# A change to a kernel

A Trainium2 kernel in Tile. Each change is traced through the code before it is run; then its result is given, and at the end why.

## The inputs

From the reference program:

~~~python
D_MODEL = 1024
BATCH = 1
SEQ = 256
DEPTH = 2
EPS = 1e-6
HEAD_DIM = 64
ATTN_PATTERNS = ((128, 1), (512, 4), (2048, 16))
N_ATTN_GROUPS = 3
HEADS_PER_GROUP = 8
N_ATTN_HEADS = N_ATTN_GROUPS * HEADS_PER_GROUP
ATTN_WIDTH = N_ATTN_HEADS * HEAD_DIM
ATTN_OUT_WIDTH = HEADS_PER_GROUP * HEAD_DIM
ROPE_THETA = 10000.0
SSD_WIDTH = 2 * D_MODEL
SSD_HEAD_DIM = 64
SSD_HEADS = SSD_WIDTH // SSD_HEAD_DIM
SSD_GROUPS = 8
SSD_HEADS_PER_GROUP = SSD_HEADS // SSD_GROUPS
SSD_STATE = 128
SSD_CHUNK = 128
SSD_CONV = 4
SSD_XBC_WIDTH = SSD_WIDTH + 2 * SSD_GROUPS * SSD_STATE
LRU_BLOCKS = 16
LRU_BLOCK_WIDTH = 80
LRU_WIDTH = LRU_BLOCKS * LRU_BLOCK_WIDTH
LRU_CONV = 4
LRU_C = 8.0
N_BRANCHES = 3
IN_SPLITS = (ATTN_WIDTH, ATTN_WIDTH, ATTN_WIDTH, SSD_WIDTH, SSD_XBC_WIDTH, SSD_HEADS,
             LRU_WIDTH, LRU_WIDTH, N_BRANCHES * D_MODEL)
IN_COLS = sum(IN_SPLITS)
MOE_GROUPS = 4
EXPERTS_PER_GROUP = 8
N_EXPERTS = MOE_GROUPS * EXPERTS_PER_GROUP
TOP_K = 2
~~~

The reference program's inputs, by name, type and shape:

~~~text
x: float32 [1, 256, 1024]
c: float32 [1, 1024]
positions: int32 [1, 256]
ada_w: float32 [2, 1024, 6144]
ada_b: float32 [2, 6144]
norm1_g: float32 [2, 1024]
norm2_g: float32 [2, 1024]
w_in: float32 [2, 1024, 16416]
ssd_conv_w: float32 [2, 4, 4096]
ssd_conv_b: float32 [2, 4096]
ssd_dt_bias: float32 [2, 32]
ssd_a_log: float32 [2, 32]
ssd_d: float32 [2, 32]
ssd_norm_g: float32 [2, 2048]
lru_conv_w: float32 [2, 4, 1280]
lru_conv_b: float32 [2, 1280]
lru_w_r: float32 [2, 16, 80, 80]
lru_b_r: float32 [2, 1280]
lru_w_i: float32 [2, 16, 80, 80]
lru_b_i: float32 [2, 1280]
lru_lambda: float32 [2, 1280]
w_br_attn: float32 [2, 512, 1024]
w_br_ssd: float32 [2, 2048, 1024]
w_br_lru: float32 [2, 1280, 1024]
w_out: float32 [2, 1024, 1024]
router_wg: float32 [2, 1024, 4]
router_bg: float32 [2, 4]
router_we: float32 [2, 1024, 4, 8]
router_be: float32 [2, 4, 8]
exp_w_gate: float32 [2, 32, 1024, 512]
exp_w_up: float32 [2, 32, 1024, 512]
exp_w_down: float32 [2, 32, 512, 1024]
final_g: float32 [1024]
~~~

## The kernel

This version passes the check below. Parts that the changes do not touch are left out, as marked.

~~~python
import math
from collections import deque
from contextlib import ExitStack
import numpy as np
import concourse.bass as bass
import concourse.tile as tile
from concourse import mybir
F32 = mybir.dt.float32
F32R = mybir.dt.float32r
I32 = mybir.dt.int32
AF = mybir.ActivationFunctionType
OP = mybir.AluOpType
AX = mybir.AxisListType
DEPTH = 2
EPS = 1e-6
NEG = -1e30
CAP = 64
SSD_EVERY = 3
N_PAGES, N_HALF = 41, 10
DENSE, BRANCH, OUT, MOE, MOE_END = (4, 8), (99, 9), (99, 6), (99, 4), (99, 18)
Q0, K0, V0, Z0, X0, DT0, LG0, LX0, MG0 = 0, 1536, 3072, 4608, 6656, 10752, 10784, 12064, 13344
def _chunks():
    ch = []
    def put(kind, i, c0, n=512):
        ch.append((kind, i, [(c0, c0 + n)]))
    b0, c0 = X0 + 2048, X0 + 3072
    for s in range(2):
        put("B", s, b0 + 512 * s)
        put("C", s, c0 + 512 * s)
        put("X", 2 * s, X0 + 1024 * s)
        put("X", 2 * s + 1, X0 + 1024 * s + 512)
    for g in range(3):
        put("v", g, V0 + 512 * g)
    for hp in range(4):
        for kind, base in (("q", Q0), ("k", K0)):
            ch.append((kind, hp, [(base + (8 * g + 2 * hp + j) * 64 + 32 * e, base + (8 * g + 2 * hp + j) * 64 + 32 * e + 32)
                                  for e in range(2) for g in range(3) for j in range(2)]))
    for i in range(4):
        put("z", i, Z0 + 512 * i)
    for n in range(2):
        put("m", (n, 1), MG0 + 1024 + 512 * n)
    put("lx", 0, LX0)
    put("lx", 1, LX0 + 512)
    ch.append(("lxg", 0, [(LX0 + 1024, LX0 + 1280), (LG0, LG0 + 256)]))
    put("lg", 0, LG0 + 256)
    put("lg", 1, LG0 + 768)
    for b in (0, 2):
        for n in range(2):
            put("m", (n, b), MG0 + 1024 * b + 512 * n)
    return ch
CHUNKS = _chunks()
CHUNK_W = [sum(hi - lo for lo, hi in pieces) for _, _, pieces in CHUNKS]
CHUNK_AT = [1024 * sum(CHUNK_W[:i]) for i in range(len(CHUNKS) + 1)]
def _straddles(i):
    return 0 < i < 10 and (128 * i) % 80 != 0
LRU_B = [0]
for _i in range(10):
    LRU_B.append(LRU_B[-1] + (4 if _straddles(_i) else 2))
_COLS = {}
# ... lines 60 to 65 left out
NCOL = _nc
_CONST = {}
# ... lines 68 to 70 left out
    def put(name, a):
        off = sum(p.shape[1] for p in parts)
        _CONST[name] = (off, off + a.shape[1])
        parts.append(np.ascontiguousarray(a, dtype=np.float32))
    le = (i[:, None] <= i[None, :]).astype(np.float32)
# ... lines 76 to 97 left out
CONSTS = _consts()
def bc(ap, shape):
    return ap.to_broadcast(shape)
class Pages:
    def __init__(self, pool, n):
        self.pool, self.n, self.live, self.on_free = pool, n, 0, None
        self.peak = 0
    def get(self, shape, dtype, name):
        assert self.live < self.n, name
        self.live += 1
        self.peak = max(self.peak, self.live)
        return self.pool.tile(shape, dtype, name=name, tag="page")
    def free(self, n=1):
        self.live -= n
        if self.on_free:
            self.on_free()
class Ring:
    def __init__(self, nc, pages, loads):
        self.nc, self.pages, self.loads = nc, pages, deque(loads)
        self.ready = deque()
        self.reserve = 0
        self.ahead = 8
        pages.on_free = self.pump
        self.on = False
    def start(self):
        self.on = True
        self.pump()
    def pump(self):
        while self.on and self.loads and len(self.ready) < self.ahead and self.pages.live < self.pages.n - self.reserve:
            self.issue()
    def issue(self):
        shape, src = self.loads.popleft()
        t = self.pages.get(shape, F32, "w")
        self.nc.sync.dma_start(t, src)
        self.ready.append(t)
    def take(self):
        if not self.ready:
            self.issue()
        t = self.ready.popleft()
        self.pump()
        return t
class Side:
    def __init__(self):
        self.clock, self.threads = 0, []
    def add(self, gen):
        self.threads.append([self.clock, gen])
    def tick(self, most=3):
        self.clock += 1
        n = 0
        for t in list(self.threads):
            if n >= most:
                break
            if t[0] <= self.clock:
                n += 1
                try:
                    t[0] = self.clock + next(t[1])
                except StopIteration:
                    self.threads.remove(t)
    def drain(self, keep=0):
        while len(self.threads) > keep:
            self.tick(99)
def trunk(tc, a, out, dbg=None):
    nc = tc.nc
    ctx = ExitStack()
    with ctx:
        cpool = ctx.enter_context(tc.tile_pool(name="const", bufs=1))
        small = ctx.enter_context(tc.tile_pool(name="small", bufs=1))
        ppool = ctx.enter_context(tc.tile_pool(name="pages", bufs=N_PAGES))
        psum = ctx.enter_context(tc.tile_pool(name="ps", bufs=1, space=bass.MemoryType.PSUM))
        Trunk(tc, nc, a, out, cpool, small, ppool, psum, dbg).run()
class Trunk:
    def __init__(self, tc, nc, a, out, cpool, small, ppool, psum, dbg):
        self.tc, self.nc, self.a, self.out = tc, nc, a, out
        self.cpool, self.small, self.psum = cpool, small, psum
        self.dbg = dbg
        self.pages = Pages(ppool, N_PAGES)
        self.side = Side()
        self.nmain = 0
        self.nsplit = 0
    def dump(self, name, ap):
        if self.dbg and name in self.dbg:
            self.nc.gpsimd.dma_start(self.dbg[name], ap)
    def const(self, name):
        lo, hi = _CONST[name]
        return self.cn[:, lo:hi]
    def col(self, l, name):
        lo, hi = _COLS[name]
        return self.cols[l][:, lo:hi]
    def k(self, shape, name, bufs=2, dtype=F32):
        return self.small.tile(shape, dtype, name=name, tag=name, bufs=bufs)
    def half(self, shape, name, dtype=F32):
        return self.small.tile(shape, dtype, name=name, tag="half", bufs=N_HALF)
    def warm(self, f, after):
        t = self.k([128, 1], "warm", 1)
        self.act(t, after, f, scale=0.0)
    def pm(self):
        t = self.psum.tile([128, 512], F32, name="pm", tag="pm", bufs=4)
        return t
    def ps(self):
        t = self.psum.tile([128, 512], F32, name="pside", tag="pside", bufs=4)
        return t
    def mm(self, o, l, r, start=True, stop=True):
        self.nc.tensor.matmul(o, l, r, start=start, stop=stop, skip_group_check=True)
    def mm3(self, o, lh, ll, rh, rl, start, stop):
        self.mm(o, lh, rh, start, False)
        self.mm(o, lh, rl, False, False)
        self.mm(o, ll, rh, False, stop)
    def tr(self, o, i):
        self.nc.tensor.transpose(o, i, self.ident)
    def act(self, o, i, f, **kw):
        self.nc.scalar.activation(out=o, in_=i, func=f, **kw)
    def copy(self, o, i):
        self.nc.scalar.activation(out=o, in_=i, func=AF.Copy)
    def tt(self, o, x, y, op):
        self.nc.vector.tensor_tensor(out=o, in0=x, in1=y, op=op)
    def ts(self, o, x, s1, op0, s2=None, op1=None):
        if op1 is None:
            self.nc.vector.tensor_scalar(o, x, s1, None, op0=op0)
        else:
            self.nc.vector.tensor_scalar(o, x, s1, s2, op0=op0, op1=op1)
    def stt(self, o, x, s, y, op0, op1):
        self.nc.vector.scalar_tensor_tensor(out=o, in0=x, scalar=s, in1=y, op0=op0, op1=op1)
    def rmax(self, o, x):
        self.nc.vector.tensor_reduce(out=o, in_=x, axis=AX.X, op=OP.max)
    def rsum(self, o, x):
        self.nc.vector.tensor_reduce(out=o, in_=x, axis=AX.X, op=OP.add)
    def split_act(self, hi, lo, src, n=None):
        self.copy(hi, src)
        self.tt(lo, src, hi.bitcast(F32), OP.subtract)
    def run(self):
        nc, a = self.nc, self.a
        self.cn = self.cpool.tile([128, CONSTS.shape[1]], F32, name="cn")
        self.cols = [self.cpool.tile([128, NCOL], F32, name=f"cols{l}") for l in range(DEPTH)]
        self.rows = [self.cpool.tile([128, 100], F32, name=f"rows{l}") for l in range(DEPTH)]
        self.x = [self.pages.get([128, 1024], F32, f"x{b}") for b in range(2)]
        cT = self.cpool.tile([128, 8], F32, name="cT")
        pos = self.cpool.tile([128, 2], I32, name="pos")
# ... lines 235 to 238 left out
        nc.scalar.dma_start(self.cn, a["consts"])
        nc.gpsimd.dma_start(pos, a["positions"])
        nc.gpsimd.dma_start(self.rows[0], a["rows"][0])
        nc.gpsimd.dma_start(self.cols[1], a["cols"][1])
        nc.gpsimd.dma_start(self.rows[1], a["rows"][1])
        self.ident = self.const("ident")
        self.eps = self.cpool.tile([128, 1], F32, name="eps")
        nc.vector.memset(self.eps, EPS)
        self.ler = self.cpool.tile([128, 128], F32R, name="ler")
        self.gtr = self.cpool.tile([128, 128], F32R, name="gtr")
        self.acol = [self.cpool.tile([128, 32], F32, name=f"acol{l}") for l in range(DEPTH)]
        ca = self.k([128, 8], "ca", 1)
        self.act(ca, cT, AF.Silu)
        self.c32 = self.cpool.tile([128, 8, 32], F32, name="c32")
        nc.vector.tensor_copy(self.c32, bc(ca[:, :, None], [128, 8, 32]))
        jobs = self.jobs = [self.layer_jobs(l) for l in range(DEPTH)]
        loads = []
        for l in range(DEPTH):
            for phase in jobs[l]:
                for j in phase:
                    loads += j.loads
            loads += self.expert_loads(l)
        self.ring = Ring(nc, self.pages, loads)
        self.norm_claim(True)
        self.ring.reserve, self.ring.ahead = 6, 99
        self.ring.start()
        self.pos_in = pos
        for l in range(DEPTH):
            self.layer(l, jobs[l])
        self.final()
    def rope_tables(self, pos):
        nc = self.nc
        pf = self.k([128, 2], "pf", 1)
        nc.vector.tensor_copy(pf, pos)
        self.cos = self.cpool.tile([128, 2, 32], F32, name="cos")
        self.sin = self.cpool.tile([128, 2, 32], F32, name="sin")
        self.nsin = self.cpool.tile([128, 2, 32], F32, name="nsin")
        ang = self.k([128, 2, 32], "ang", 1)
        kk = self.k([128, 2, 32], "angk", 1)
        for b in range(2):
            self.ts(ang[:, b], self.const("freq"), pf[:, b:b + 1], OP.mult)
        big = 12582912.0
        self.ts(kk, ang, 1.0 / (2 * math.pi), OP.mult, big, OP.add)
        self.ts(kk, kk, big, OP.subtract)
        c1 = 6.28125
        c2 = 0.0019350051879882812
        c3 = 2 * math.pi - c1 - c2
        for c in (c1, c2, c3):
            self.stt(ang, kk, -c, ang, OP.mult, OP.add)
        self.ts(ang, ang, math.pi - 1e-6, OP.min, -(math.pi - 1e-6), OP.max)
        self.act(self.sin, ang, AF.Sin)
        self.stt(kk, ang, -1.0, ang, OP.mult, OP.max)
        self.ts(kk, kk, -1.0, OP.mult, math.pi / 2, OP.add)
        self.act(self.cos, kk, AF.Sin)
        self.ts(self.nsin, self.sin, -1.0, OP.mult)
    def ada_job(self, l, n, kind, i):
        return Job(self, "ada", [([128, 2, 512], self.a["ada_w"][l, n, q]) for q in range(4)], (l, n, kind, i))
    def ada_finish(self, job):
# ... lines 297 to 311 left out
        for t in range(4):
            self.mm(p[:, t:t + 1], co[:, t * 128:(t + 1) * 128], sel)
        o = self.acol[l][:, i:i + 4]
        bias = {0: "bsc1", 8: "bsh1", 16: "bsc2", 24: "bsh2"}[i - i % 8]
        b = self.col(l, bias)[:, i % 8:i % 8 + 4]
        self.tt(o, p[:, 0:4], b, OP.add)
        if i < 8 or 16 <= i < 24:
            g = self.col(l, "n1" if i < 8 else "n2")[:, i % 8:i % 8 + 4]
            self.stt(o, o, 1.0, g, OP.add, OP.mult)
    def rstd(self, o, ss, n):
        self.act(o, ss, AF.Sqrt, scale=1.0 / n, bias=self.eps)
        self.nc.vector.reciprocal(o, o)
    def norm(self, b, junk):
        ss = self.k([128, 2], "ss", 4)
        for n in range(2):
            sl = slice(512 * n, 512 * n + 512)
            self.act(junk[:, sl], self.x[b][:, sl], AF.Square, accum_out=ss[:, n:n + 1])
            if n == 0:
                self.ts(ss[:, 0:1], ss[:, 0:1], 1.0 / 1024, OP.mult, EPS, OP.add)
        r = self.k([128, 1], "rs", 4)
        self.act(r, ss[:, 1:2], AF.Sqrt, scale=1.0 / 1024, bias=ss[:, 0:1])
        self.nc.vector.reciprocal(r, r)
        return r
    def norm_claim(self, split):
        self.xn = [self.pages.get([128, 1024], F32, "xn") for b in range(2)]
        self.hT = [self.pages.get([128, 4, 256], F32, "hT") for h in range(2)]
        if split:
            self.hh = [self.pages.get([128, 4, 256], F32R, "hh") for h in range(2)]
            self.hl = [self.pages.get([128, 4, 256], F32R, "hl") for h in range(2)]
    def normed(self):
        for b in range(2):
            r = self.norm(b, self.xn[b])
            self.ts(self.xn[b], self.x[b], r, OP.mult)
        return r
    def norm_T(self, l, which, split, then=None):
        gs = self.acol[l][:, 16 * which:16 * which + 8]
        sh = self.acol[l][:, 16 * which + 8:16 * which + 16]
        for kp in range(4):
            p = self.ps().rearrange("p (k t) -> p k t", k=2)
            for k in range(2):
                kc = 2 * kp + k
                for b in range(2):
                    self.tr(p[:, k, b * 128:(b + 1) * 128], self.xn[b][:, kc * 128:(kc + 1) * 128])
            for k in range(2):
                kc = 2 * kp + k
                o = self.hT[kc // 4][:, kc % 4]
                if k:
                    self.act(o, p[:, k], AF.Identity, scale=gs[:, kc:kc + 1], bias=sh[:, kc:kc + 1])
                else:
                    self.ts(o, p[:, k], gs[:, kc:kc + 1], OP.mult, sh[:, kc:kc + 1], OP.add)
            if split:
                h, s = kp // 2, slice(2 * (kp % 2), 2 * (kp % 2) + 2)
                self.split_act(self.hh[h][:, s], self.hl[h][:, s], self.hT[h][:, s])
            if then:
                then(kp)
    def layer_jobs(self, l):
        a = self.a
        pre = []
        if l == 0:
            for i, n in ((0, 2), (4, 3), (8, 0), (12, 1)):
                pre.append(self.ada_job(0, n, "c", i))
        main = []
        extra = [self.ada_job(l, n, "c", i) for i, n in ((16, 8), (20, 9), (24, 6), (28, 7))]
        if l == 0:
            extra += [self.ada_job(1, n, "c", i) for i, n in ((0, 2), (4, 3), (8, 0), (12, 1))]
        gates = [self.ada_job(l, n, "g", i) for i, n in ((0, 4), (1, 5), (2, 10), (3, 11))]
        for ci, (kind, i, _) in enumerate(CHUNKS):
            w = CHUNK_W[ci]
            at = a["w_in"][l:l + 1, CHUNK_AT[ci]:CHUNK_AT[ci + 1]].rearrange("o (q p k n) -> (o q) p k n", q=4, p=128, k=2)
            main.append(Job(self, "tok" if kind in "qkvm" else "feat", [([128, 2, w], at[q]) for q in range(4)], (l, kind, i), w))
            if ci == 0:
                main.append(Job(self, "dt", [([128, 8, 32], a["w_dt"][l])], (l,)))
            if kind == "m":
                n, b = i
                lo, hi = {1: (0, 8), 0: (8, 10), 2: (10, 15)}[b]
                main.append(Job(self, "branch", [([128, 2, 512], a["w_br"][l, n, q]) for q in range(lo, hi)], (l, n, b)))
            if kind == "lg" and i == 1:
                main.append(Job(self, "lru", [([128, LRU_B[2 * q + 2] - LRU_B[2 * q], 128],
                                               a["lru_w"][l][:, LRU_B[2 * q]:LRU_B[2 * q + 2]]) for q in range(5)], (l,)))
            if ci >= 1 and extra:
                main.append(extra.pop(0))
            if kind in ("lx", "lxg", "lg") and gates:
                main.append(gates.pop(0))
        assert not extra and not gates
        loads = []
        for h in range(2):
            for n in range(2):
                loads += [([128, 2, 512], a["w_out"][l, n, 2 * h + q]) for q in range(2)]
        main.append(Job(self, "out", loads, (l,)))
        return [pre, main]
    def layer(self, l, phases):
        self.l = l
        if l == 0:
            self.gate = {}
            self.begin(phases[0])
            self.normed()
            self.rope_tables(self.pos_in)
            self.nc.vector.tensor_copy(self.ler, self.const("le"))
            self.nc.vector.tensor_copy(self.gtr, self.const("gt"))
            self.go_on()
            self.begin(phases[1])
        else:
            self.normed()
        self.layer_start(l)
        self.wr = self.k([128, 8, 36], "wr", 1)
        self.nc.gpsimd.dma_start(self.wr, self.a["w_router"][l])
        self.ring.ahead, self.ring.reserve = DENSE
        self.norm_T(l, 0, True)
        self.dump(f"hT{l}", self.hT[0])
        self.pages.free(4)
        self.go_on()
        self.dump(f"x1_{l}", self.x[0])
        self.moe(l)
        self.dump(f"x2_{l}", self.x[0])
    LEAD = 4
    def begin(self, jobs):
        self.seq = [(j, q) for j in jobs for q in range(len(j.loads))]
        self.split_to = 0
        self.prepare_to(self.LEAD)
    def prepare_to(self, n):
        while self.split_to < min(n, len(self.seq)):
            j, q = self.seq[self.split_to]
            j.prepare(q)
            self.split_to += 1
    def go_on(self):
        pend = None
        for i, (j, q) in enumerate(self.seq):
            if q == 0 and j.kind == "tok" and j.arg[1] == "m" and j.arg[2][1] != 1:
                self.ring.ahead, self.ring.reserve = BRANCH
            if j.kind == "out":
                self.ring.ahead, self.ring.reserve = OUT
                if q == 0:
                    self.norm_claim(False)
            self.prepare_to(i + self.LEAD + 1)
            j.product(q)
            if pend is not None:
                pend.finish()
                pend = None
            if q == len(j.loads) - 1:
                pend = j
            self.side.tick()
        if pend is not None:
            pend.finish()
        self.side.drain()
    def softplus(self, o, x, n):
        u = self.k([128, n], "sp_u", 1)
        s = self.k([128, n], "sp_s", 1)
        q = self.k([128, n], "sp_q", 1)
        p = self.k([128, n], "sp_p", 1)
        self.stt(u, x, -1.0, x, OP.mult, OP.max)
        self.act(u, u, AF.Exp, scale=-1.0)
        self.ts(s, u, 2.0, OP.add)
        self.nc.vector.reciprocal(s, s)
        self.tt(s, s, u, OP.mult)
        self.tt(q, s, s, OP.mult)
        self.ts(p, q, 1.0 / 17, OP.mult)
        for c in (15, 13, 11, 9, 7, 5, 3):
            self.stt(p, p, 1.0 / c, q, OP.add, OP.mult)
# ... lines 470 to 472 left out
    def layer_start(self, l):
        self.xbc, self.yT, self.merged, self.rot = {}, {}, {}, {}
        self.lx, self.lg, self.vt = {}, {}, {}
        self.attn_left = 4
        self.ssd_left = 8
        self.dt = None
    def dt_start(self, l, bank):
        t = self.half([128, 256], "dtT")
        self.copy(t, bank[:, 0:256])
        self.side.add(self.dt_part(l, t))
    def dt_part(self, l, dT):
# ... lines 484 to 488 left out
        rows = self.rows[l]
# ... lines 490 to 500 left out
        av = self.av = self.k([128, 2, 32], "av", 2)
# ... lines 502 to 507 left out
        p = self.ps()
        self.mm(p[:, 0:32], self.const("gt"), av[:, 0])
        self.dec = self.k([128, 32], "dec", 2)
        self.act(self.dec, p[:, 0:32], AF.Exp)
        self.dump(f"dt{l}", dt)
        self.dt = dt
    def chunk_done(self, job):
        l, kind, i = job.arg
        B = job.banks
        if kind in ("B", "C", "X"):
# ... lines 518 to 522 left out
            self.act(page, page, AF.Silu)
            self.xbc[kind, i] = page
            if kind == "X" and i % 2:
                s = i // 2
                self.side.add(self.ssd_groups(l, range(4 * s, 4 * s + 4)))
        elif kind in ("q", "k"):
            self.rot[kind, i] = [self.rope(B[b], b) for b in range(2)]
            if kind == "k":
                self.side.add(self.attn_pair(l, i))
        elif kind == "v":
            v = self.pages.get([128, 2, 512], F32, "v")
            for b in range(2):
                self.copy(v[:, b], B[b])
            self.vt[i] = v
        elif kind in ("lx", "lxg", "lg"):
            for t in range(4):
                src = B[t // 2][:, (t % 2) * 256:(t % 2) * 256 + 256]
                if kind == "lx" or (kind == "lxg" and t < 2):
                    ti = 4 * i + t if kind == "lx" else 8 + t
                    if ti % 4 == 0:
                        self.lx[ti // 4] = self.third(ti // 4, "lx")
                    self.conv(self.lx[ti // 4][:, ti % 4], src, self.col(l, "lcw")[:, ti * 4:ti * 4 + 4],
                              self.col(l, "lcb")[:, ti:ti + 1])
                else:
                    ti = t - 2 if kind == "lxg" else 2 + 4 * i + t
                    if ti % 4 == 0:
                        self.lg[ti // 4] = self.third(ti // 4, "lg")
                    self.copy(self.lg[ti // 4][:, ti % 4], src)
        elif kind == "z":
            z = self.pages.get([128, 4, 256], F32, "z")
            for t in range(2):
                self.copy(z[:, 2 * t:2 * t + 2], B[t])
            if i == 0:
                self.zT = ([], [])
# ... lines 557 to 563 left out
    def conv(self, o, src, w, b):
        self.act(o, src, AF.Identity, scale=w[:, 3:4], bias=b)
        for s in (1, 2, 3):
            self.stt(o[:, s:], src[:, :256 - s], w[:, 3 - s:4 - s], o[:, s:], OP.mult, OP.add)
    def rope(self, src, b):
        o = self.half([128, 6, 2, 32], "rot")
        t = self.half([128, 6, 2, 32], "rott")
        s4 = src[:, 0:384].rearrange("p (e h f) -> p e h f", e=2, h=6)
        self.tt(o.rearrange("p h e f -> p e h f"), s4, bc(self.cos[:, b][:, None, None, :], [128, 2, 6, 32]), OP.mult)
        self.tt(t[:, :, 0], s4[:, 1], bc(self.nsin[:, b][:, None, :], [128, 6, 32]), OP.mult)
        self.tt(t[:, :, 1], s4[:, 0], bc(self.sin[:, b][:, None, :], [128, 6, 32]), OP.mult)
        self.tt(o, o, t, OP.add)
        return o
    def attn_pair(self, l, hp):
        T = {}
# ... lines 579 to 600 left out
        for gs in ((0, 1), (2,)):
# ... lines 602 to 613 left out
        P = [[Pa[:, j], Pb[j]] for j in range(2)]
# ... lines 615 to 624 left out
        py = self.ps()
# ... lines 626 to 643 left out
        hi, lo = self.rot[0]
# ... lines 645 to 649 left out
    def ssd_groups(self, l, groups):
        yield 1
        while self.dt is None:
            yield 1
        for g in groups:
            self.ssd_group(l, g)
            yield SSD_EVERY
        self.pages.free(2)
    def ssd_group(self, l, g):
        Bt = self.xbc["B", g // 4][:, g % 4]
        Ct = self.xbc["C", g // 4][:, g % 4]
        X = self.xbc["X", g // 2]
        xo = 2 * (g % 2)
        hs = slice(4 * g, 4 * g + 4)
        le = bc(self.const("le")[:, None, :], [128, 4, 128])
        L = self.pages.get([128, 2, 4, 128], F32, "L")
        for c in range(2):
            R = self.pages.get([128, 2, 4, 128], F32R, "R")
# ... lines 668 to 683 left out
        D = self.pages.get([128, 1024], F32, "D")
        xd = D[:, 0:512].rearrange("p (c h d) -> p c h d", c=2, h=4)
        x0 = D[:, 512:768].rearrange("p (h d) -> p h d", h=4)
        E = D[:, 768:1024].rearrange("p (j t) -> p j t", j=2)
# ... lines 688 to 721 left out
        hi = self.pages.get([128, 4, 256], F32R, "yzh")
        lo = self.pages.get([128, 4, 256], F32R, "yzl")
# ... lines 724 to 742 left out
    def third(self, u, name, dtype=F32):
        return self.pages.get([128, 4, 256], dtype, name) if u < 2 else self.half([128, 2, 256], name, dtype)
# ... lines 745 to 748 left out
        def x(i):
            return self.lx[i // 4][:, i % 4]
        def done(i):
            p = self.lp.pop(i)
            r, ig = self.lr[i // 4][:, i % 4], self.li[i // 4][:, i % 4]
            self.act(r, p[:, 0], AF.Sigmoid, bias=self.col(l, "lbr")[:, i:i + 1])
            self.act(ig, p[:, 1], AF.Sigmoid, bias=self.col(l, "lbi")[:, i:i + 1])
            self.act(self.lt[i // 4][:, i % 4], r, AF.Tanh, scale=self.k8[:, 0, i:i + 1])
            self.tt(ig, ig, x(i), OP.mult)
# ... lines 758 to 805 left out
    def wait(self, b):
        while b not in self.yT:
            self.side.tick(99)
        return self.yT[b]
    def branch_done(self, job):
        l, n, b = job.arg
        B = job.banks
# ... lines 813 to 824 left out
        if b == 2:
# ... lines 826 to 828 left out
            for u in range(2):
                p = self.ps()
                for t in range(2):
                    for bb in range(2):
                        kc = 2 * u + t
                        self.tr(p[:, t * 256 + bb * 128:t * 256 + bb * 128 + 128], mg[:, bb, kc * 128:(kc + 1) * 128])
                p3 = p.rearrange("p (t f) -> p t f", t=2)
                self.split_act(hi[:, 2 * u:2 * u + 2], lo[:, 2 * u:2 * u + 2], p3)
            self.pages.free()
            self.yT[3 + n] = ([hi], [lo])
            if n == 1:
                self.warm(AF.Sqrt, mg[:, 1, 0:1])
                self.pages.free(4)
    def out_done(self, job):
        g = self.gate[job.arg[0], 0]
        for n in range(2):
            for b in range(2):
                t = self.half([128, 512], "ot")
                sl = slice(512 * n, 512 * n + 512)
                self.tt(t, job.banks[2 * n + b], g[:, sl], OP.mult)
                self.tt(self.x[b][:, sl], self.x[b][:, sl], t, OP.add)
        self.pages.free(5)
    def expert_loads(self, l):
        a, out = self.a, []
        for i in range(16):
            for w, nq in (("exp_g", 4), ("exp_u", 4), ("exp_d", 4)):
                for q in range(nq):
                    for e in (2 * i, 2 * i + 1):
                        out.append(([128, 2, 512], a[w][l, e, q]))
        return out
    def logits(self, bank, kp):
        for kc in (2 * kp, 2 * kp + 1):
            for b in range(2):
                self.mm(bank[:, b * 36:b * 36 + 36], self.hT[kc // 4][:, kc % 4, b * 128:(b + 1) * 128], self.wr[:, kc],
                        kc + b == 0, kc == 7)
    def route(self, l, bank):
        nc = self.nc
        lg = bank[:, 0:72].rearrange("p (b e) -> p b e", b=2)
        bias = self.rows[l][:, 64:100][:, None, :]
        gl = self.k([128, 2, 4], "rgl", 1)
        le = self.k([128, 2, 4, 8], "rle", 1)
        self.tt(gl, lg[:, :, 0:4], bc(bias[:, :, 0:4], [128, 2, 4]), OP.add)
        self.tt(le.rearrange("p b g e -> p b (g e)"), lg[:, :, 4:36], bc(bias[:, :, 4:36], [128, 2, 32]), OP.add)
        self.dump(f"lg{l}", le)
        le = le.rearrange("p b g e -> p (b g) e")
        m = self.k([128, 2, 1], "rm", 1)
        oh = self.k([128, 2, 4], "roh", 1)
        eg = self.k([128, 2, 4], "reg", 1)
        pg = self.k([128, 2, 1], "rpg", 1)
        m1 = self.k([128, 8, 1], "rm1", 1)
        m2 = self.k([128, 8, 1], "rm2", 1)
        o1 = self.k([128, 8, 8], "ro1", 1)
        o2 = self.k([128, 8, 8], "ro2", 1)
        lx = self.k([128, 8, 8], "rlx", 1)
        def first_max(o, x, mx, wts, r, n):
            t = self.k([128, r, 1], f"rfm{r}", 2)
            self.rmax(mx, x)
            yield
            self.tt(o, x, bc(mx, [128, r, n]), OP.is_equal)
            yield
            self.tt(o, o, bc(wts[:, None, :], [128, r, n]), OP.mult)
            yield
            self.rmax(t, o)
            yield
            self.tt(o, o, bc(t, [128, r, n]), OP.is_equal)
            yield
        def experts():
            yield from first_max(o1, le, m1, self.const("w8"), 8, 8)
            self.stt(lx, o1, -3e38, le, OP.mult, OP.add)
            yield
            yield from first_max(o2, lx, m2, self.const("w8"), 8, 8)
        def groups():
            yield from first_max(oh, gl, m, self.const("w4"), 2, 4)
            self.tt(eg, gl, bc(m, [128, 2, 4]), OP.subtract)
            yield
            self.act(eg, eg, AF.Exp)
            yield
            self.rsum(pg, eg)
            yield
# ... lines 908 to 913 left out
        A = self.k([128, 2, 4, 8], "rA", 1)
# ... lines 915 to 928 left out
        e4 = e2.rearrange("p (b g) e -> p b (g e)", b=2)
        self.ts(w1, e4, 1.0, OP.add)
        self.tt(w1, w1, bc(pg, [128, 2, 4]), OP.mult)
        nc.vector.reciprocal(w1, w1)
        self.tt(w1, w1, oh, OP.mult)
        self.tt(w2, w1, e4, OP.mult)
        W = self.W = self.k([128, 2, 32], "rW", 1)
        r8 = lambda ap: bc(ap.rearrange("p b g -> p (b g)")[:, :, None], [128, 8, 8])
        self.tt(o1, o1, r8(w1), OP.mult)
        self.tt(o2, o2, r8(w2), OP.mult)
# ... lines 939 to 943 left out
        mf = self.k([128, 1], "rmf", 1)
        def rest():
            self.stt(self.wo, self.pos, float(CAP) + 0.5, W, OP.is_gt, OP.mult)
            self.rmax(mf, p2[:, 64:96])
            nc.vector.tensor_copy(self.most, mf)
        return rest
    def moe(self, l):
        nc, ring, pages = self.nc, self.ring, self.pages
        xn = self.xn
        self.warm(AF.Exp, self.normed())
        bank = self.pm()
        self.norm_T(l, 1, False, lambda kp: self.logits(bank, kp))
        rest = self.route(l, bank)
        pages.free(2)
        acol = self.acol[l]
        gs, sh = acol[:, 16:24], acol[:, 24:32]
        g2 = self.gate[l, 1]
        st = {}
        def gather(i):
            SS = self.half([128, 2, 2, 128], "S")
            S, Sw = SS[:, 0], SS[:, 1]
            at = [(b, e, slice(64 * e, 64 * e + 64), self.pos[:, b, 2 * i + e:2 * i + e + 1]) for b in range(2) for e in range(2)]
            for b, e, sl, pe in at:
                self.ts(S[:, b, sl], self.const("slot"), pe, OP.is_equal)
            for b, e, sl, pe in at:
                self.ts(Sw[:, b, sl], self.const("slot"), pe, OP.is_equal, self.W[:, b, 2 * i + e:2 * i + e + 1], OP.mult)
            xe = pages.get([128, 8, 128], F32, "xe")
            for h in range(2):
                p = self.ps().rearrange("p (k s) -> p k s", k=4)
                for k in range(4):
                    kc = 4 * h + k
                    for b in range(2):
                        self.mm(p[:, k], xn[b][:, kc * 128:(kc + 1) * 128], S[:, b], b == 0, b == 1)
                for k in range(4):
                    kc = 4 * h + k
                    if k % 2:
                        self.act(xe[:, kc], p[:, k], AF.Identity, scale=gs[:, kc:kc + 1], bias=sh[:, kc:kc + 1])
                    else:
                        self.ts(xe[:, kc], p[:, k], gs[:, kc:kc + 1], OP.mult, sh[:, kc:kc + 1], OP.add)
            p = self.ps()
            for b in range(2):
                self.tr(p[:, b * 128:(b + 1) * 128], Sw[:, b])
            SwT = self.half([128, 2, 128], "SwT")
            nc.vector.tensor_copy(SwT.rearrange("p b t -> p (b t)"), p[:, 0:256])
            st[i] = (xe, SwT)
        def up_part(i):
            xe, SwT = st[i]
            pb = []
            for w in range(2):
                p = self.pm()
                for q in range(4):
                    wa, wb = ring.take(), ring.take()
                    for k in range(2):
                        kc = 2 * q + k
                        for e, wt in ((0, wa), (1, wb)):
                            self.mm(p[64 * e:64 * e + 64], xe[:, kc, 64 * e:64 * e + 64], wt[:, k], kc == 0, kc == 7)
                    pages.free(2)
                pb.append(p)
            pages.free()
            av = self.half([128, 512], "ea")
            self.act(av, pb[0], AF.Silu)
            self.tt(av, av, pb[1], OP.mult)
            return av
        def down_part(i, av):
            p = self.ps()
            for k in range(4):
                self.tr(p[:, k * 128:(k + 1) * 128], av[:, k * 128:(k + 1) * 128])
            aT = self.half([128, 4, 128], "eaT")
            self.copy(aT.rearrange("p k s -> p (k s)"), p)
            ye = pages.get([128, 1024], F32, "ye")
            for n in range(2):
                p = self.pm()
                for q in range(2):
                    wa, wb = ring.take(), ring.take()
                    for k in range(2):
                        kc = 2 * q + k
                        for e, wt in ((0, wa), (1, wb)):
                            self.mm(p[64 * e:64 * e + 64], aT[:, kc, 64 * e:64 * e + 64], wt[:, k], kc == 0, kc == 3)
                    pages.free(2)
                sl = slice(512 * n, 512 * n + 512)
                self.tt(ye[:, sl], p, g2[:, sl], OP.mult)
            return ye
        def combine(i, ye):
            SwT = st[i][1]
            for n in range(2):
                for b in range(2):
                    p = self.ps()
                    sl = slice(512 * n, 512 * n + 512)
                    self.mm(p, SwT[:, b], ye[:, sl])
                    self.tt(self.x[b][:, sl], self.x[b][:, sl], p, OP.add)
            pages.free()
        gather(0)
        ring.ahead, ring.reserve = MOE
        ring.pump()
        rest()
        ye = None
        for i in range(16):
            if i == 13:
                ring.ahead, ring.reserve = MOE_END
            av = up_part(i)
            if i == 15:
                self.warm(AF.Sqrt, av[:, 0:1])
            if ye is not None:
                combine(i - 1, ye)
            if i + 1 < 16:
                gather(i + 1)
            if i == 14 and l + 1 < DEPTH:
                keep = self.xn, self.hT
                self.norm_claim(True)
                nxt = self.xn, self.hT
                self.xn, self.hT = keep
            ye = down_part(i, av)
        if l + 1 < DEPTH:
            self.begin(self.jobs[l + 1][1])
        combine(15, ye)
        self.overflow(l, xn)
        pages.free(3)
        if l + 1 < DEPTH:
            self.xn, self.hT = nxt
    def overflow(self, l, xn):
        nc, tc, a = self.nc, self.tc, self.a
        flag = nc.values_load(self.most[0:1, 0:1], min_val=0, max_val=256)
        with tc.If(flag > CAP):
            hT = self.hT = [self.pages.get([128, 4, 256], F32, "hT") for h in range(2)]
            self.norm_T(l, 1, False)
            with tc.For_i(0, 32, 1) as e:
                pw = {}
                for w in ("exp_g", "exp_u"):
                    pw[w] = [self.pm(), self.pm()]
                    for q in range(4):
                        t = self.pages.pool.tile([128, 2, 512], F32, name="ow", tag="page")
                        nc.sync.dma_start(t, a[w][l, bass.ds(e, 1), q].rearrange("o p k n -> (o p) k n"))
                        for k in range(2):
                            kc = 2 * q + k
                            for b in range(2):
                                self.mm(pw[w][b], hT[kc // 4][:, kc % 4, b * 128:(b + 1) * 128], t[:, k], kc == 0, kc == 7)
                aT = []
                for b in range(2):
                    av = self.half([128, 512], "oa")
                    self.act(av, pw["exp_g"][b], AF.Silu)
                    self.tt(av, av, pw["exp_u"][b], OP.mult)
                    p = self.ps()
                    for k in range(4):
                        self.tr(p[:, k * 128:(k + 1) * 128], av[:, k * 128:(k + 1) * 128])
                    t = self.half([128, 4, 128], "oaT")
                    self.copy(t.rearrange("p k s -> p (k s)"), p)
                    aT.append(t)
                for n in range(2):
                    pd = [self.pm(), self.pm()]
                    for q in range(2):
                        t = self.pages.pool.tile([128, 2, 512], F32, name="ow", tag="page")
                        nc.sync.dma_start(t, a["exp_d"][l, bass.ds(e, 1), 2 * n + q].rearrange("o p k n -> (o p) k n"))
                        for k in range(2):
                            kc = 2 * q + k
                            for b in range(2):
                                self.mm(pd[b], aT[b][:, kc], t[:, k], kc == 0, kc == 3)
                    sl = slice(512 * n, 512 * n + 512)
                    for b in range(2):
                        t = self.half([128, 512], "oy")
                        self.tt(t, pd[b], self.gate[l, 1][:, sl], OP.mult)
                        self.stt(self.x[b][:, sl], t, self.wo[:, b, bass.ds(e, 1)], self.x[b][:, sl], OP.mult, OP.add)
            self.pages.free(2)
    def final(self):
        nc = self.nc
        fg = self.pages.get([128, 1024], F32, "fg")
        src = self.a["final_g"]
        nc.gpsimd.dma_start(fg, bass.AP(tensor=src.tensor, offset=src.offset, ap=[[0, 128], [1, 1024]]))
        for b in range(2):
            o = self.pages.get([128, 1024], F32, "o")
            r = self.norm(b, o)
            self.stt(o, self.x[b], r, fg, OP.mult, OP.mult)
            nc.sync.dma_start(self.out[b * 128:(b + 1) * 128], o)
class Job:
    def __init__(self, T, kind, loads, arg, width=512):
        self.T, self.kind, self.loads, self.arg, self.width = T, kind, loads, arg, width
        self.hl = {}
    def prepare(self, q):
        T = self.T
# ... lines 1122 to 1126 left out
        hi = T.pages.get(shape, F32R, "wh")
        lo = T.pages.get(shape, F32R, "wl")
# ... lines 1129 to 1140 left out
        self.hl[q] = (hi, lo)
# ... lines 1142 to 1166 left out
        hi, lo = self.hl.pop(q)
# ... lines 1168 to 1204 left out
    def finish(self):
        T = self.T
        if self.kind in ("lru", "dt"):
            return
        {"ada": T.ada_finish, "tok": T.chunk_done, "feat": T.chunk_done, "branch": T.branch_done,
         "out": T.out_done}[self.kind](self)
def _tiles(w, rows, n):
    lead = w.shape[:-2]
    k = len(lead)
    w = w.reshape(lead + (rows // 256, 2, 128, n, 512))
    return np.ascontiguousarray(w.transpose(tuple(range(k)) + (k + 3, k, k + 2, k + 1, k + 4)))
def lay_out(inp):
    L = DEPTH
    f = {k: np.asarray(v) for k, v in inp.items()}
    def cols(v):
        return v.reshape(L, -1, 128).transpose(0, 2, 1)
# ... lines 1221 to 1240 left out
        at, before = slice(128 * i, 128 * i + 128), slice(128 * i - 128, 128 * i)
# ... lines 1242 to 1268 left out
def kernel(**inputs):
# ... lines 1270 to 1273 left out
    for name, arr in lay_out(inputs).items():
        arrays[f"in_{name}_dram"] = arr
        args[name] = nc.dram_tensor(f"in_{name}_dram", arr.shape, mybir.dt.from_np(arr.dtype), kind="ExternalInput").ap()
    out = nc.dram_tensor("out_0_dram", (256, 1024), F32, kind="ExternalOutput").ap()
# ... lines 1278 to 1282 left out
~~~

## The check

Each version is built for the chip and then run in the instruction-level simulator with its race detector on. The run must end, and the outputs must be finite and agree with the reference within bounds. A version can fail by a data race, a semaphore race, a deadlock, NaN or inf, wrong values, a read of memory that it has not written, or a refusal by the build. The simulator fills memory that was never written with NaN and refuses most reads of bytes that still belong to an earlier tile. Tile gives a tile its slot at its first write; tiles of one tag take their slots in the order in which the code first writes them, while other ready work may be reordered; a deadlock over slots is found when the kernel is built.

## Change 1, to the kernel above

~~~diff
--- before.py
+++ after.py
@@ -1,6 +1,6 @@
 import math
 from collections import deque
-from contextlib import ExitStack
+from contextlib import ExitStack, nullcontext
 import numpy as np
 import concourse.bass as bass
 import concourse.tile as tile
@@ -15,9 +15,9 @@
 EPS = 1e-6
 NEG = -1e30
 CAP = 64
-SSD_EVERY = 3
+SSD_EVERY = 4
 N_PAGES, N_HALF = 41, 10
-DENSE, BRANCH, OUT, MOE, MOE_END = (4, 8), (99, 9), (99, 6), (99, 4), (99, 18)
+DENSE, BRANCH, OUT, MOE, MOE_END = (4, 8), (99, 9), (99, 3), (99, 4), (99, 18)
 Q0, K0, V0, Z0, X0, DT0, LG0, LX0, MG0 = 0, 1536, 3072, 4608, 6656, 10752, 10784, 12064, 13344
 def _chunks():
     ch = []
@@ -174,6 +174,7 @@
         self.side = Side()
         self.nmain = 0
         self.nsplit = 0
+        self.table_op = None
     def dump(self, name, ap):
         if self.dbg and name in self.dbg:
             self.nc.gpsimd.dma_start(self.dbg[name], ap)
@@ -196,8 +197,10 @@
     def ps(self):
         t = self.psum.tile([128, 512], F32, name="pside", tag="pside", bufs=4)
         return t
+    def after(self, ins):
+        return self.tc.issue_after(ins) if ins else nullcontext()
     def mm(self, o, l, r, start=True, stop=True):
-        self.nc.tensor.matmul(o, l, r, start=start, stop=stop, skip_group_check=True)
+        return self.nc.tensor.matmul(o, l, r, start=start, stop=stop, skip_group_check=True)
     def mm3(self, o, lh, ll, rh, rl, start, stop):
         self.mm(o, lh, rh, start, False)
         self.mm(o, lh, rl, False, False)
@@ -205,7 +208,11 @@
     def tr(self, o, i):
         self.nc.tensor.transpose(o, i, self.ident)
     def act(self, o, i, f, **kw):
-        self.nc.scalar.activation(out=o, in_=i, func=f, **kw)
+        if f in (AF.Copy, AF.Identity, AF.Square):
+            self.nc.scalar.activation(out=o, in_=i, func=f, **kw)
+            return
+        with self.after(self.table_op):
+            self.table_op = self.nc.scalar.activation(out=o, in_=i, func=f, **kw).ins
     def copy(self, o, i):
         self.nc.scalar.activation(out=o, in_=i, func=AF.Copy)
     def tt(self, o, x, y, op):
@@ -259,7 +266,7 @@
                     loads += j.loads
             loads += self.expert_loads(l)
         self.ring = Ring(nc, self.pages, loads)
-        self.norm_claim(True)
+        self.dense_claim()
         self.ring.reserve, self.ring.ahead = 6, 99
         self.ring.start()
         self.pos_in = pos
@@ -332,38 +339,67 @@
         self.act(r, ss[:, 1:2], AF.Sqrt, scale=1.0 / 1024, bias=ss[:, 0:1])
         self.nc.vector.reciprocal(r, r)
         return r
-    def norm_claim(self, split):
-        self.xn = [self.pages.get([128, 1024], F32, "xn") for b in range(2)]
-        self.hT = [self.pages.get([128, 4, 256], F32, "hT") for h in range(2)]
-        if split:
-            self.hh = [self.pages.get([128, 4, 256], F32R, "hh") for h in range(2)]
-            self.hl = [self.pages.get([128, 4, 256], F32R, "hl") for h in range(2)]
-    def normed(self):
+    def dense_claim(self):
+        self.hT, self.hh, self.hl = [[self.pages.get([128, 4, 256], d, n) for h in range(2)]
+                                     for n, d in (("hT", F32), ("hh", F32R), ("hl", F32R))]
+    def dense_norm(self, l):
+        self.dg = []
         for b in range(2):
-            r = self.norm(b, self.xn[b])
-            self.ts(self.xn[b], self.x[b], r, OP.mult)
-        return r
-    def norm_T(self, l, which, split, then=None):
-        gs = self.acol[l][:, 16 * which:16 * which + 8]
-        sh = self.acol[l][:, 16 * which + 8:16 * which + 16]
+            d = self.half([128, 128], "dg")
+            self.ts(d, self.ident, self.norm(b, self.hh[b].rearrange("p k t -> p (k t)")), OP.mult)
+            self.dg.append(d)
+    def dense_T(self, l):
         for kp in range(4):
             p = self.ps().rearrange("p (k t) -> p k t", k=2)
             for k in range(2):
                 kc = 2 * kp + k
                 for b in range(2):
-                    self.tr(p[:, k, b * 128:(b + 1) * 128], self.xn[b][:, kc * 128:(kc + 1) * 128])
+                    self.mm(p[:, k, b * 128:(b + 1) * 128], self.x[b][:, kc * 128:(kc + 1) * 128], self.dg[b])
+            h, s = kp // 2, slice(2 * (kp % 2), 2 * (kp % 2) + 2)
+            self.modulate(l, 0, kp, p)
+            self.split_act(self.hh[h][:, s], self.hl[h][:, s], self.hT[h][:, s])
+        self.pages.free(2)
+    def modulate(self, l, which, kp, p):
+        gs = self.acol[l][:, 16 * which:16 * which + 8]
+        sh = self.acol[l][:, 16 * which + 8:16 * which + 16]
+        for k in range(2):
+            kc = 2 * kp + k
+            o = self.hT[kc // 4][:, kc % 4]
+            if k:
+                self.act(o, p[:, k], AF.Identity, scale=gs[:, kc:kc + 1], bias=sh[:, kc:kc + 1])
+            else:
+                self.ts(o, p[:, k], gs[:, kc:kc + 1], OP.mult, sh[:, kc:kc + 1], OP.add)
+    def x_T(self, kp, xn):
+        p = self.ps().rearrange("p (k t) -> p k t", k=2)
+        for k in range(2):
+            kc = 2 * kp + k
+            for b in range(2):
+                self.tr(p[:, k, b * 128:(b + 1) * 128], xn[b][:, kc * 128:(kc + 1) * 128])
+        return p
+    def router_start(self, l):
+        gs, sh = self.acol[l][:, 16:24], self.acol[l][:, 24:32]
+        wr = self.k([128, 8, 36], "wr", 1)
+        self.nc.gpsimd.dma_start(wr, self.a["w_router"][l])
+        yield 1
+        p = self.ps()
+        for kc in range(8):
+            self.mm(p[:, 0:36], bc(sh[:, kc:kc + 1], [128, 128]), wr[:, kc], kc == 0, kc == 7)
+        self.rbias = self.k([128, 36], "rbias", 1)
+        self.tt(self.rbias, p[:, 0:36], self.rows[l][:, 64:100], OP.add)
+        self.tt(wr, wr, bc(gs[:, :, None], [128, 8, 36]), OP.mult)
+        self.wr = wr
+    def logits(self, n):
+        if n == 0:
+            self.lbank = self.pm()
+        for kp in (2 * n, 2 * n + 1):
+            p = self.x_T(kp, self.x)
+            o = self.hT[kp // 2][:, 2 * (kp % 2):2 * (kp % 2) + 2]
+            self.copy(o[:, 0], p[:, 0])
+            self.nc.vector.tensor_copy(o[:, 1], p[:, 1])
             for k in range(2):
                 kc = 2 * kp + k
-                o = self.hT[kc // 4][:, kc % 4]
-                if k:
-                    self.act(o, p[:, k], AF.Identity, scale=gs[:, kc:kc + 1], bias=sh[:, kc:kc + 1])
-                else:
-                    self.ts(o, p[:, k], gs[:, kc:kc + 1], OP.mult, sh[:, kc:kc + 1], OP.add)
-            if split:
-                h, s = kp // 2, slice(2 * (kp % 2), 2 * (kp % 2) + 2)
-                self.split_act(self.hh[h][:, s], self.hl[h][:, s], self.hT[h][:, s])
-            if then:
-                then(kp)
+                for b in range(2):
+                    self.mm(self.lbank[:, b * 36:b * 36 + 36], o[:, k, b * 128:(b + 1) * 128], self.wr[:, kc], kc + b == 0, kc == 7)
     def layer_jobs(self, l):
         a = self.a
         pre = []
@@ -404,21 +440,18 @@
         if l == 0:
             self.gate = {}
             self.begin(phases[0])
-            self.normed()
+            self.dense_norm(l)
             self.rope_tables(self.pos_in)
             self.nc.vector.tensor_copy(self.ler, self.const("le"))
             self.nc.vector.tensor_copy(self.gtr, self.const("gt"))
             self.go_on()
-            self.begin(phases[1])
         else:
-            self.normed()
+            self.dense_norm(l)
+        self.begin(phases[1])
         self.layer_start(l)
-        self.wr = self.k([128, 8, 36], "wr", 1)
-        self.nc.gpsimd.dma_start(self.wr, self.a["w_router"][l])
         self.ring.ahead, self.ring.reserve = DENSE
-        self.norm_T(l, 0, True)
+        self.dense_T(l)
         self.dump(f"hT{l}", self.hT[0])
-        self.pages.free(4)
         self.go_on()
         self.dump(f"x1_{l}", self.x[0])
         self.moe(l)
@@ -441,7 +474,8 @@
             if j.kind == "out":
                 self.ring.ahead, self.ring.reserve = OUT
                 if q == 0:
-                    self.norm_claim(False)
+                    self.xn, self.hT = [[self.pages.get([128, 1024], F32, n).rearrange(r, t=256) for b in range(2)]
+                                        for n, r in (("xn", "p (k t) -> p (k t)"), ("hT", "p (k t) -> p k t"))]
             self.prepare_to(i + self.LEAD + 1)
             j.product(q)
             if pend is not None:
@@ -529,6 +563,8 @@
             self.rot[kind, i] = [self.rope(B[b], b) for b in range(2)]
             if kind == "k":
                 self.side.add(self.attn_pair(l, i))
+                if i == 3:
+                    self.side.add(self.router_start(l))
         elif kind == "v":
             v = self.pages.get([128, 2, 512], F32, "v")
             for b in range(2):
@@ -847,6 +883,7 @@
                 sl = slice(512 * n, 512 * n + 512)
                 self.tt(t, job.banks[2 * n + b], g[:, sl], OP.mult)
                 self.tt(self.x[b][:, sl], self.x[b][:, sl], t, OP.add)
+            self.logits(n)
         self.pages.free(5)
     def expert_loads(self, l):
         a, out = self.a, []
@@ -856,19 +893,13 @@
                     for e in (2 * i, 2 * i + 1):
                         out.append(([128, 2, 512], a[w][l, e, q]))
         return out
-    def logits(self, bank, kp):
-        for kc in (2 * kp, 2 * kp + 1):
-            for b in range(2):
-                self.mm(bank[:, b * 36:b * 36 + 36], self.hT[kc // 4][:, kc % 4, b * 128:(b + 1) * 128], self.wr[:, kc],
-                        kc + b == 0, kc == 7)
-    def route(self, l, bank):
+    def route(self, l, r):
         nc = self.nc
-        lg = bank[:, 0:72].rearrange("p (b e) -> p b e", b=2)
-        bias = self.rows[l][:, 64:100][:, None, :]
         gl = self.k([128, 2, 4], "rgl", 1)
         le = self.k([128, 2, 4, 8], "rle", 1)
-        self.tt(gl, lg[:, :, 0:4], bc(bias[:, :, 0:4], [128, 2, 4]), OP.add)
-        self.tt(le.rearrange("p b g e -> p b (g e)"), lg[:, :, 4:36], bc(bias[:, :, 4:36], [128, 2, 32]), OP.add)
+        for o, lo, hi in ((gl, 0, 4), (le.rearrange("p b g e -> p b (g e)"), 4, 36)):
+            for b in range(2):
+                self.stt(o[:, b], self.lbank[:, 36 * b + lo:36 * b + hi], r[b], self.rbias[:, lo:hi], OP.mult, OP.add)
         self.dump(f"lg{l}", le)
         le = le.rearrange("p b g e -> p (b g) e")
         m = self.k([128, 2, 1], "rm", 1)
@@ -950,10 +981,13 @@
     def moe(self, l):
         nc, ring, pages = self.nc, self.ring, self.pages
         xn = self.xn
-        self.warm(AF.Exp, self.normed())
-        bank = self.pm()
-        self.norm_T(l, 1, False, lambda kp: self.logits(bank, kp))
-        rest = self.route(l, bank)
+        r = []
+        for b in range(2):
+            r.append(self.norm(b, xn[b]))
+        self.warm(AF.Exp, r[1])
+        for b in range(2):
+            self.ts(xn[b], self.x[b], r[b], OP.mult)
+        rest = self.route(l, r)
         pages.free(2)
         acol = self.acol[l]
         gs, sh = acol[:, 16:24], acol[:, 24:32]
@@ -1004,12 +1038,14 @@
             self.act(av, pb[0], AF.Silu)
             self.tt(av, av, pb[1], OP.mult)
             return av
-        def down_part(i, av):
+        def turn(av):
             p = self.ps()
             for k in range(4):
                 self.tr(p[:, k * 128:(k + 1) * 128], av[:, k * 128:(k + 1) * 128])
             aT = self.half([128, 4, 128], "eaT")
             self.copy(aT.rearrange("p k s -> p (k s)"), p)
+            return aT
+        def down_part(i, aT):
             ye = pages.get([128, 1024], F32, "ye")
             for n in range(2):
                 p = self.pm()
@@ -1040,33 +1076,32 @@
         for i in range(16):
             if i == 13:
                 ring.ahead, ring.reserve = MOE_END
+            if i == 15:
+                self.table_op = None
+                self.overflow(l, xn)
+                self.table_op = None
             av = up_part(i)
             if i == 15:
                 self.warm(AF.Sqrt, av[:, 0:1])
+            aT = turn(av)
             if ye is not None:
                 combine(i - 1, ye)
             if i + 1 < 16:
                 gather(i + 1)
             if i == 14 and l + 1 < DEPTH:
-                keep = self.xn, self.hT
-                self.norm_claim(True)
-                nxt = self.xn, self.hT
-                self.xn, self.hT = keep
-            ye = down_part(i, av)
-        if l + 1 < DEPTH:
-            self.begin(self.jobs[l + 1][1])
+                self.dense_claim()
+            ye = down_part(i, aT)
         combine(15, ye)
-        self.overflow(l, xn)
         pages.free(3)
-        if l + 1 < DEPTH:
-            self.xn, self.hT = nxt
     def overflow(self, l, xn):
         nc, tc, a = self.nc, self.tc, self.a
         flag = nc.values_load(self.most[0:1, 0:1], min_val=0, max_val=256)
         with tc.If(flag > CAP):
             hT = self.hT = [self.pages.get([128, 4, 256], F32, "hT") for h in range(2)]
-            self.norm_T(l, 1, False)
+            for kp in range(4):
+                self.modulate(l, 1, kp, self.x_T(kp, xn))
             with tc.For_i(0, 32, 1) as e:
+                self.table_op = None
                 pw = {}
                 for w in ("exp_g", "exp_u"):
                     pw[w] = [self.pm(), self.pm()]
~~~

### Trace

1. Diff, in order.
   - Constants: `SSD_EVERY` 3 to 4, and `OUT` reserve 6 to 3 (tag "page", 41 slots).
   - `after`, `table_op`, `act`: NoSync edges between ACT operations other than Copy, Identity and Square.
   - `mm` returns its instruction.
   - `dense_claim` takes six pages instead of eight. `dense_norm` and `dense_T` replace the scaled `xn` by two "dg" half tiles and matmuls.
   - `modulate` and `x_T` are split out.
   - `router_start` is a side thread with "wr", "rbias" and one pside bank.
   - `logits(n)` moves into `out_done`, with one pm bank `lbank`.
   - `go_on` claims `xn` and `hT` as rearranged views.
   - `route` scales by r after the matmul.
   - `turn` is split from `down_part`.
   - `overflow` moves from the end to i == 15, and the keep/nxt swap goes.

2. `act` edges. `self.table_op = ...activation(...).ins` is set in code order, so each edge runs from an earlier ACT instruction to a later one. Data edges also point forward in code order, so no cycle arises from the pair. Does an edge cross a block? `table_op = None` stands before `overflow`, first in the `For_i` body, and after `overflow`. Between `If` and `For_i` only `x_T` and `modulate` run: transposes, Identity and vector work, none of which touches `table_op`. Closed.

3. `dense_norm`. For b = 0, 1, Square writes `hh[b]` as junk, 1024 columns from the flattened [128,4,256]. Both halves are plain writes, and nothing reads hh before `split_act` rewrites all of it. `d = ident * r` writes all 128x128. A "dg" tile holds one of 10 half slots, two in total, until `dense_T`. In layer 0 the ada jobs run meanwhile, and `ada_finish` is partly left out, but eight slots remain for it.

4. `dense_T`. Stationary is `x[b][:, kc*128:...]` (token by feature), moving is `dg[b]` (token by token), so the output is feature by token, equal to x transposed times r. Trip kp=0 writes columns 0-127 and 128-255 for k=0, and 256-511 for k=1. Each matmul has start=True in one bank. The Trainium skill's PSUM page says a first matmul clears bits and not data, so the earlier three regions keep their values, and none accumulates afterwards. kp=3 gives kc 6, 7 and `hT[1][:, 2:4]`. `free(2)` returns hT and leaves hh and hl, four pages, as before.

5. `router_start`. It is added after k 3, chunk index 19. `acol[l][:,16:32]` comes from the four ada jobs placed behind chunks 1 to 4, so it is written. The DMA fills all of `wr`. Eight matmuls with the stationary `bc(sh[:,kc:kc+1],[128,128])` give the sum of sh times wr on every partition. It has a zero step along the free dimension only, with the partition step intact. Then `wr *= gs` follows the matmuls as a tracked write after read. Is `self.wr` set before `out_done`? Finish for "out" comes before `side.drain()`, but the z, lx, lg, m and branch jobs lie between, each load with a tick. The thread needs two. It closes on that count.

6. `logits(n)`. For n=0, kp is 0, 1, reading x columns 0-511, just added; for n=1, kp is 2, 3, columns 512-1023. In `lbank`, kc=0 b=0 starts and clears the bank bits; kc=0 b=1 at columns 36-71 finds them clear and overwrites; kc=1 to 7 add. No second start follows, so the sums hold.

7. Does `lbank` lack a slot? The pm tag has 4 slots and `job.banks` has four entries. At n=0 banks 0 and 1 have had their last reads before `lbank` is first written, so a slot comes free. Banks 2 and 3 are read by VectorE with nothing behind `lbank`. No cycle.

8. `route`. The original logit is sum((x·r·gs+sh)·w)+bias; the new one is r·sum(x·gs·w) + (sum(sh·w)+bias). These are equal. `stt` reads `lbank` from PSUM as its only PSUM tensor, with r[b] [128,1] and rbias in SBUF. Shapes are [128,4] and [128,32]. `rs` has four buffers, enough for two.

9. Views. xn is `p (k t) -> p (k t)`, still [128,1024]; hT is [128,4,256]. In `moe`, `norm` uses xn as junk and `ts` then rewrites all 1024 columns before `gather`. Good.

10. Pages with `OUT` reserve 3. The pump stops at live 38. `prepare` takes two, 40 at most; the assert allows 41. A branch finish taking hi and lo from 38 also reaches 40. Lines of `prepare` and `branch_done` are left out, as are those deciding what `SSD_EVERY` 4 holds longer; no printed line shows an excess. In `moe`, live 38 plus xe is 39, then reserve 4 lowers it.

11. `overflow` at i == 15. `gather(15)` ran in trip 14, so xn has no later reader outside. `combine(14)` and `combine(15)` add to x afterwards; addition order only. pm needs four banks in the block, and up_part(15) has not begun. Reserve 18 since i = 13 leaves over a dozen pages for hT and "ow". Halves held are SwT 14 and 15, well under ten.

12. Names across `overflow`. `dense_claim()` at i == 14 sets `self.hT`; `overflow` at i == 15 then does `hT = self.hT = [...]`, and nothing restores it. So layer 1's `dense_T` uses the tiles made inside `tc.If`. Are stale bytes read? `modulate` writes each `hT[kc//4][:, kc%4]` on all 256 columns before `split_act` reads the pair, whether the branch ran or not. The tiles stay live through those accesses because release depends on all accessors. The count balances too: two pages for the never-written dense hT stand in for these two, which overflow's `free(2)` subtracted. What remains is whether a tile first written inside the If may be used outside; the Trainium skill does not say. hh and hl keep the names from `dense_claim`.

13. `turn`. eaT is written before `combine` and `gather(i+1)`. Halves live are SwT(i-1), SwT(i), eaT, SS and SwT(i+1), five of ten. `begin(phases[1])` now follows `dense_norm`; for l=1 it prepares four, eight pages, after the moe pages are freed. Closed.

14. Forecast. No certain fault was found. The riskiest new access is layer 1's use of the `hT` tiles born in the conditional; the full write in `modulate`, `o = self.hT[kc // 4][:, kc % 4]`, ahead of `split_act`, closes it for values. The smaller doubt is a page assert from `SSD_EVERY`, hidden in omitted lines. A pass is expected.

Verdict before the run: it passes the check (chance of passing: 70 in 100).

### Result

The version passed the check.

## Why change 1 passed

A near version deadlocked:

~~~text
DeadlockException: Deadlock detected!
Tile hT_8115 (needed by I-8114, BassTileConditionalBlock from kernel.py::1093) is waiting for a slot of tag 'page' of pool 'pages' (bufs=41); only 31 of that tag's slots are held (by gate_5034, w_7939, w_7941, w_7947, w_7949, w_7955, w_7957, w_7963, w_7965, w_7972, w_7974, w_7980, w_7982, w_7988, w_7990, w_7996, w_7998, w_8000, w_8024, w_8077, w_8079, w_8087, w_8089, w_8095, w_8097, x0_72, x1_73, xe_8035, xn_6085, xn_6086, ye_8067), but this control-flow block can't start until as many are free as its body uses.
If the tiles on a line above must be live at the same time, raise bufs= for their tag or give some of them another tag.
[cut]
~~~

From that version to this one (the hunks that bear on the fault; 7 others are left out):

~~~diff
--- before.py
+++ after.py
@@ -1068,11 +1075,10 @@
         ye = None
         for i in range(16):
-            if i == 8:
-                ring.reserve = 10
-            if i == 10:
-                self.overflow(l, xn)
-                ring.ahead, ring.reserve = MOE
             if i == 13:
                 ring.ahead, ring.reserve = MOE_END
+            if i == 15:
+                self.table_op = None
+                self.overflow(l, xn)
+                self.table_op = None
             av = up_part(i)
             if i == 15:
~~~

The riskiest place is the slot demand of `overflow`. The near version's message states the rule: a control-flow block "can't start until as many are free as its body uses". The printed body asks for two hT pages and, per `For_i` trip, eight plus four "ow" pages: 14 requests. No run shows how Tile counts them.

The near version set `ring.reserve = 10`, so the pump could fill to 31 pages before `self.overflow(l, xn)` at i == 10. The message lists exactly 31 holders: 24 w tiles, x0, x1, gate, two xn, xe and ye. Ten slots were left, too few. The w tiles feed expert matmuls that first write `pm` tiles after the block's own `pm` tiles in code order, so they stay held while it waits.

Here `MOE_END` has set reserve 18 since i == 13, and the block comes at i == 15. In layer 0, trip 14 pumps to 23, then xe, six dense pages and ye make 31. `down_part` frees eight, leaving 23. Layer 1 has no dense claim and also stands at 23. So at least 18 slots are free, against 14 requests; in layer 0 the six dense pages are counted in `live` but not yet written, so they hold no slot. Inside the block, hT raises live to 25 and `self.pages.free(2)` returns it to 23, so the pump issues no load inside the `If`.

On a chip. No chip run of this version is shown, and a pass in the simulator leaves that open.

The trace in hindsight. The forecast was right. Step 11 decided it: "Reserve 18 since i = 13 leaves over a dozen pages". The margin is real, at least 18 free, but the step counted neither the live pages nor the body's demand, and did not have the rule, as the message puts it, that the block can't start until as many of the tag's slots are free as its body uses.

Step 5 is false at "chunk index 19": k 3 is index 18 in `CHUNKS`.

Step 10 rested on the left-out `prepare` and `branch_done`; it also does not mention the four xn and hT pages claimed at the first out load, before any pump under reserve 3; up to there `BRANCH`'s reserve 9 stops the pump at 32. The pass settles the page assert, and step 12's doubt about using hT tiles first written inside the `If`.

To carry over. When a conditional block whose body asks for fewer tiles of a tag than that tag's bufs is moved among prefetching code, count the slots of that tag held at that point, prefetched loads included, and compare the remainder with everything the block's body asks for of that tag.
